# A change to a kernel

A Trainium2 kernel in Tile for eight cores. Each change is traced through the code before it is run; then its result is given, and at the end why.

## The reference

~~~python
import math
import jax, jax.numpy as jnp
from jax import lax
import numpy as np
D_MODEL = 1024
BATCH = 1
SEQ = 1024
DEPTH = 1
PLE_DIM = 256
ATTN_HEADS = 16
HEAD_DIM = 64
ATTN_WIDTH = ATTN_HEADS * HEAD_DIM
POOL_WINDOWS = (2, 4, 8, 16)
N_POOL_GROUPS = len(POOL_WINDOWS)
POOL_GROUP_DIM = 256
POOL_WIDTH = N_POOL_GROUPS * POOL_GROUP_DIM
MIX_WIDTH = ATTN_WIDTH + POOL_WIDTH
Q_BLOCK = 128
EPS = 1e-6
SPLIT_SIZES = (ATTN_WIDTH, ATTN_WIDTH, ATTN_WIDTH, ATTN_WIDTH, ATTN_HEADS, POOL_WIDTH, POOL_WIDTH)
IN_COLS = sum(SPLIT_SIZES)
SPLIT_POINTS = tuple(int(v) for v in np.cumsum(SPLIT_SIZES)[:-1])
kernel_name = "hymba_fox_pool_hybrid"
def rms_norm(x, g):
    xf = x.astype(jnp.float32)
    y = xf * lax.rsqrt(jnp.mean(xf * xf, axis=-1, keepdims=True) + EPS)
    return (y * g.astype(jnp.float32)).astype(x.dtype)
def multi_scale_pool(u, w_pool, pool_scale):
    B, S, _ = u.shape
    ug = u.reshape(B, S, N_POOL_GROUPS, POOL_GROUP_DIM).astype(jnp.float32)
    cs = jnp.cumsum(ug, axis=1)
    pos = jnp.arange(1, S + 1, dtype=jnp.float32)
    outs = []
    for g, w in enumerate(POOL_WINDOWS):
        c = cs[:, :, g]
        shifted = jnp.pad(c, ((0, 0), (w, 0), (0, 0)))[:, :S]
        count = jnp.minimum(pos, float(w))[None, :, None]
        outs.append((c - shifted) / count - ug[:, :, g])
    pooled = jnp.stack(outs, axis=2).astype(u.dtype)
    mixed = jnp.einsum('bsgc,gcd->bsgd', pooled, w_pool)
    return mixed.reshape(B, S, POOL_WIDTH) * pool_scale
def forgetting_attention(q, k, v, log_f):
    B, S, H, Dh = q.shape
    scale = 1.0 / math.sqrt(Dh)
    c = jnp.cumsum(log_f, axis=1).transpose(0, 2, 1)
    qh = q.transpose(0, 2, 1, 3)
    kh = k.transpose(0, 2, 1, 3)
    vh = v.transpose(0, 2, 1, 3)
    tri = jnp.tril(jnp.ones((Q_BLOCK, Q_BLOCK), dtype=bool))
    outs = []
    for i in range(S // Q_BLOCK):
        q0 = i * Q_BLOCK
        end = q0 + Q_BLOCK
        qb = qh[:, :, q0:end]
        kb = kh[:, :, :end]
        vb = vh[:, :, :end]
        s = jnp.einsum('bhqd,bhkd->bhqk', qb, kb,
                       preferred_element_type=jnp.float32) * scale
        s = s + c[:, :, q0:end, None] - c[:, :, None, :end]
        mask = jnp.concatenate([jnp.ones((Q_BLOCK, q0), dtype=bool), tri], axis=1)
        s = jnp.where(mask[None, None], s, -jnp.inf)
        pr = jax.nn.softmax(s, axis=-1)
        outs.append(jnp.einsum('bhqk,bhkd->bhqd', pr.astype(v.dtype), vb))
    o = jnp.concatenate(outs, axis=2)
    return o.transpose(0, 2, 1, 3)
def setup_float32(seed: int = 0) -> dict:
    key = jax.random.key(0)
    ks = jax.random.split(key, 12)
    f32 = jnp.float32
    x = jax.random.normal(ks[0], (BATCH, SEQ, D_MODEL), f32)
    p = jax.random.normal(ks[1], (DEPTH, BATCH, SEQ, PLE_DIM), f32)
    norm_pre = 1.0 + 0.05 * jax.random.normal(ks[2], (DEPTH, D_MODEL), f32)
    norm_post = 1.0 + 0.05 * jax.random.normal(ks[3], (DEPTH, D_MODEL), f32)
    w_in = jax.random.normal(ks[4], (DEPTH, D_MODEL, IN_COLS), f32) * D_MODEL ** -0.5
    b_f = 3.0 + 0.5 * jax.random.normal(ks[5], (DEPTH, ATTN_HEADS), f32)
    w_pool = jax.random.normal(ks[6], (DEPTH, N_POOL_GROUPS, POOL_GROUP_DIM, POOL_GROUP_DIM), f32) * POOL_GROUP_DIM ** -0.5
    pool_scale = 1.0 + 0.1 * jax.random.normal(ks[7], (DEPTH, POOL_WIDTH), f32)
    w_out = jax.random.normal(ks[8], (DEPTH, MIX_WIDTH, D_MODEL), f32) * MIX_WIDTH ** -0.5
    w_pg = jax.random.normal(ks[9], (DEPTH, D_MODEL, D_MODEL), f32) * D_MODEL ** -0.5
    w_pe = jax.random.normal(ks[10], (DEPTH, PLE_DIM, D_MODEL), f32) * (0.5 * PLE_DIM ** -0.5)
    return {"x": x, "p": p, "norm_pre": norm_pre, "norm_post": norm_post,
            "w_in": w_in, "b_f": b_f, "w_pool": w_pool, "pool_scale": pool_scale,
            "w_out": w_out, "w_pg": w_pg, "w_pe": w_pe}
def reference_float32(x, p, norm_pre, norm_post, w_in, b_f, w_pool, pool_scale, w_out, w_pg, w_pe):
    B, S, _ = x.shape
    h = x
    for i in range(DEPTH):
        hn = rms_norm(h, norm_pre[i])
        proj = hn @ w_in[i]
        q, k, v, z_attn, f_logit, u_pool, z_pool = jnp.split(proj, SPLIT_POINTS, axis=-1)
        log_f = jax.nn.log_sigmoid(f_logit.astype(jnp.float32) + b_f[i].astype(jnp.float32))
        attn = forgetting_attention(
            q.reshape(B, S, ATTN_HEADS, HEAD_DIM),
            k.reshape(B, S, ATTN_HEADS, HEAD_DIM),
            v.reshape(B, S, ATTN_HEADS, HEAD_DIM), log_f)
        attn = attn.reshape(B, S, ATTN_WIDTH) * jax.nn.silu(z_attn)
        pool = multi_scale_pool(u_pool, w_pool[i], pool_scale[i]) * jax.nn.silu(z_pool)
        mix = jnp.concatenate([attn, pool], axis=-1) @ w_out[i]
        h = h + rms_norm(mix, norm_post[i])
        gate = jax.nn.sigmoid(h @ w_pg[i])
        h = h + gate * (p[i] @ w_pe[i])
    return h
_drawn_inputs = setup_float32
def setup_float32(seed=0):
    import zlib
    import numpy as np
    out = dict(_drawn_inputs(seed))
    spreads = {}
    factors = {}
    for name, (base, spread) in spreads.items():
        noise = np.random.default_rng([zlib.crc32(name.encode()), seed]).standard_normal(out[name].shape)
        drawn = base * np.exp(spread * noise) if base else spread * noise
        out[name] = __import__('jax').numpy.asarray(drawn.astype(out[name].dtype))
    for name, factor in factors.items():
        out[name] = (out[name] * factor).astype(out[name].dtype)
    return out
def setup_inputs():
    return {k: jnp.asarray(v).astype(jnp.bfloat16) for k, v in setup_float32(0).items()}
def reference(**inputs):
    out = reference_float32(**{k: v.astype(jnp.float32) for k, v in inputs.items()})
    return jax.tree.map(lambda v: v.astype(jnp.bfloat16), out)
~~~

## The kernel

This version passes the check below. Parts that the changes do not touch are left out, as marked.

~~~python
import numpy as np
import ml_dtypes
import concourse.bass as bass
import concourse.tile as tile
from concourse import mybir
from concourse.libnrt import PhysicalAddress, get_dma_mask_from_physical, logical_to_physical_core_id
BF = mybir.dt.bfloat16
F32 = mybir.dt.float32
AF = mybir.ActivationFunctionType
OP = mybir.AluOpType
AX = mybir.AxisListType
ET = mybir.EngineType
GROUPS = [list(range(8))]
S = 1024
D = 1024
NEG = -1e30
ZMIN = -40.0
CH = (5, 3)
T0 = [sum(CH[:c]) for c in range(len(CH))]
RW = [16 * n for n in CH]
RO = [16 * t for t in T0]
LAST = len(CH) - 1
LOW, HIGH = 1e-25, 1e25
PRIO = [
# ... lines 25 to 45 left out
def input_shard_spec():
    ax = ("core_a", "core_b", "hbm")
    return {
        "b_f": (None, ax),
        "w_pool": (None, ("core_a", "core_b"), None, "hbm"),
        "pool_scale": (None, ax),
    }
# ... lines 53 to 73 left out
    def op(self, name, choices, r=(), w=(), bias=0):
        choices[0][2]()
class Plan:
    BANKS = 7
    LAT = {("PE", "PE"): 0, ("ACT", "ACT"): 150, ("DVE", "DVE"): 130}
    def __init__(self):
        self.ops = []
        self.writers = {}
        self.readers = {}
        self.at = {}
    def arrive(self, key, t):
        self.at[key] = t
    def op(self, name, choices, r=(), w=(), bias=0):
        deps = set()
        for k in list(r) + [k for k in w if k.startswith("B:")]:
            deps.update(self.writers.get(k, ()))
        i = len(self.ops)
        soft = set()
        for k in r:
            if k.startswith("B:"):
                soft.update(self.readers.get(k, ()))
                self.readers.setdefault(k, []).append(i)
        soft -= deps
        t0 = max([self.at.get(k, 0) for k in r], default=0)
        banks = [k for k in list(dict.fromkeys(list(r) + list(w))) if k.startswith("B:")]
        self.ops.append(dict(name=name, ch=choices, deps=deps | soft, soft=soft, t0=t0, banks=banks, bias=bias))
        for k in w:
            if k.startswith("B:"):
                self.writers[k] = [i]
            else:
                self.writers.setdefault(k, []).append(i)
        return i
    def lat(self, a, b):
        if (a, b) in self.LAT:
            return self.LAT[a, b]
        if a == "DMA":
            return 950
        if b == "DMA":
            return 450 if a == "POOL" else 1150
        return 260
    def prepare(self):
        ops = self.ops
        n = len(ops)
        self.succ = [[] for _ in range(n)]
        for i, o in enumerate(ops):
            for d in o["deps"]:
                self.succ[d].append(i)
        self.users = {}
        for i, o in enumerate(ops):
            for b in o["banks"]:
                self.users.setdefault(b, set()).add(i)
        self.base = [[(d, d in o["soft"]) for d in o["deps"]] for o in ops]
    def solve(self, extra):
        ops, succ = self.ops, self.succ
        n = len(ops)
        rank = [0.0] * n
        for i in range(n - 1, -1, -1):
            o = ops[i]
            e = o["ch"][0][0]
            best = 0
            for s in succ[i]:
                best = max(best, rank[s] + self.lat(e, ops[s]["ch"][0][0]))
            rank[i] = best + min(x[1] for x in o["ch"]) + o["bias"]
        rank = [r + x for r, x in zip(rank, extra)]
        left = {b: len(u) for b, u in self.users.items()}
        slots = [0.0] * self.BANKS
        held, free, end, eng_of = {}, {}, {}, {}
        ndep = [len(o["deps"]) for o in ops]
        ready = {i: {} for i in range(n) if ndep[i] == 0}
        order = []
        while ready:
            slots.sort()
            cands = []
            for i, dep_t in ready.items():
                o = ops[i]
                new = [b for b in o["banks"] if b not in held]
                if len(new) > len(slots):
                    continue
                tb = slots[len(new) - 1] if new else 0
                pick = None
                for (e, c, fn) in o["ch"]:
                    if e not in dep_t:
                        t = o["t0"]
                        for d, soft in self.base[i]:
                            t = max(t, end[d] + (0 if soft and eng_of[d] == e else self.lat(eng_of[d], e)))
                        dep_t[e] = t
                    t = max(dep_t[e], tb, free.get(e, 0))
                    if pick is None or t + c < pick[0] + pick[1]:
                        pick = (t, c, e, fn, i, new)
# ... lines 163 to 167 left out
            for b in new:
                slots.pop(0)
                held[b] = 0
            end[i] = t + c
            eng_of[i] = e
            free[e] = t + c
            for b in ops[i]["banks"]:
                held[b] = max(held[b], t + c)
                left[b] -= 1
# ... lines 177 to 179 left out
            for s in succ[i]:
                ndep[s] -= 1
                if ndep[s] == 0:
                    ready[s] = {}
            order.append((t, i, fn))
        assert len(order) == n, "cyclic plan"
        return max(end.values()), order, end, eng_of
    def place(self, prio):
        self.prepare()
        best = self.solve(prio)
        span, order, end, eng_of = best
        self.end = end
        self.span = span
        last = 1200.0
        idle = []
        for t, i, fn in sorted((x for x in order if eng_of[x[1]] == "PE"), key=lambda x: x[0]):
            m = int((t - last - 350) / 266)
            if m > 0:
                idle.append((last + 1, -1, lambda m=m: self.spin(m)))
            last = end[i]
        order = order + idle
        order.sort(key=lambda x: (x[0], x[1]))
        return order
def pe(*cols):
    return sum(max(27.0, c / 1.95 + 2.5) for c in cols)
def act_ps(n):
    return n / 1.2 + 52
def act_sb(n):
    return n / 1.2 + 94
def kernel(tc, ins, outs):
# ... lines 210 to 225 left out
    with tc.sbuf_pool(name="sb", bufs=1) as sb, tc.psum_pool(name="ps", bufs=1) as ps, \
            tc.manual_schedule(engines={ET.PE, ET.Activation, ET.DVE, ET.SP}):
        T, V, A, G = nc.tensor, nc.vector, nc.scalar, nc.gpsimd
        P = Plan()
        warm = ps.tile([128, 512], F32, name="warm", tag="w", bufs=1)
        wsrc = sb.tile([128, 512], BF, name="wsrc")
        V.memset(wsrc[:], 0.0)
        def spin(m):
            for _ in range(m):
                T.matmul(warm[:], wsrc[:, 0:128], wsrc[:], start=True, stop=True)
        P.spin = spin
        kept = {}
        def st(name, shape, dt=BF, **kw):
            if kw:
                return sb.tile(shape, dt, name=name, **kw)
            if name not in kept:
                kept[name] = sb.tile(shape, dt, name=name)
            return kept[name]
# ... lines 244 to 267 left out
        def win(lo, n):
            return w_in[:, :, bass.ds(lo, n)]
        def early_loads():
            ld.dma_start(out=xi[:], in_=x[bass.ds(pid * 128, 128), :])
            ld.dma_start(out=wu[:], in_=win(grp * 256 + 4112, 256))
            ld.dma_start(out=wpl[:], in_=w_pool)
            ld.dma_start(out=wq[:], in_=win(pid * 128, 128))
            ld.dma_start(out=wk[:], in_=win(pid * 128 + 1024, 128))
# ... lines 276 to 289 left out
            ld.dma_start(out=woa[:], in_=w_out[:, 0:8, :])
        def load_wpg(i):
            V.memset(wpg[0:1, 4 * i, 0:1], 0.0)
            ld.dma_start(out=wpg[:, 4 * i:4 * i + 4, :], in_=w_pg[:, 4 * i:4 * i + 4, :])
        for k, t in dict(xi=3870, xo=21000, consts=3000, g16=3300, wu=5700, wpl=6000, wq=7500, wk=8900, wvf=16700, bfb=16700,
                         tri=16900, wz=18400, wzp=19900, psc=19900, pools=20200, po=21000, wpe=22800, wob=29200,
                         woa=35500).items():
            P.arrive(k, t)
        eps = st("eps", [128, 1], F32)
        V.memset(eps[:], 1e-6)
        ones_f = st("ones_f", [128, 128], F32)
        V.memset(ones_f[:], 1.0)
        ones_b = st("ones_b", [128, 128])
        V.memset(ones_b[:], 1.0)
        c3 = st("c3", [128, 8, 128])
        V.memset(c3[:], 0.0)
        pfx = st("pfx", [128, 9, 2], F32)
        V.memset(pfx[:, 0:1, :], 0.0)
        qa = [st(f"qa{h}", [128, S]) for h in range(2)]
        ka = [st(f"ka{h}", [128, S]) for h in range(2)]
        vn = st("vn", [128, 8, 2, 65])
        V.memset(vn[:, :, :, 64:65], 1.0)
        for h in range(2):
            G.memset(ka[h][64:128, :], 0.0)
            G.memset(ka[h][96:99, :], -1.0)
            V.memset(qa[h][64:128, :], 1.0)
        B = {}
        def bank(key, shape, dt=F32):
            if key not in B:
                B[key] = ps.tile(shape, dt, name=key.replace(":", "_"), tag="b", bufs=7)
            return B[key]
        def evac(name, n, src, dst, r, w, scale=None, two=False, bias=0):
            def fa():
                A.activation(dst(), src(), AF.Copy, **({} if scale is None else dict(scale=scale)))
            def fv():
                if scale is None:
                    V.tensor_copy(dst(), src())
                else:
                    V.tensor_scalar(dst(), src(), scale, None, OP.mult)
            P.op(name, [("ACT", act_ps(n), fa), ("DVE", n / (1.92 if two else 0.96) + 65, fv)], r, w, bias)
        ssq = st("ssq", [128, 3], F32)
        lms = st("lms", [128, 1], F32)
        rs = st("rs", [128, 1], F32)
        xn = st("xn", [128, D])
        xown = st("xown", [128, 4, 2, 128])
        xall = st("xall", [128, 8192])
        xg = [xall[:, q * 2048:(q + 1) * 2048].rearrange("p (r k t) -> p r k t", r=8, k=2) for q in range(4)]
        land = xall[:].rearrange("p (r f) -> p r f", r=8)
        gT = st("gT", [128, 16], F32)
        xoT = st("xoT", [128, 8, 128])
        P.op("loads", [("SP", 10, early_loads)], (), ("early",))
        P.op("st0", [("ACT", 615, lambda: A.activation(xn[:, 0:512], xi[:, 0:512], AF.Square, accum_out=ssq[:, 0:1]))], ("xi",), ("ssq0",))
        P.op("st1", [("DVE", 600, lambda: V.scalar_tensor_tensor(xn[:, 512:1024], xi[:, 512:1024], 1.0, xi[:, 512:1024], OP.mult, OP.mult, accum_out=ssq[:, 1:2]))], ("xi",), ("ssq1",))
        P.op("st2", [("DVE", 70, lambda: V.tensor_tensor(ssq[:, 2:3], ssq[:, 0:1], ssq[:, 1:2], OP.add))], ("ssq0", "ssq1"), ("ssq2",))
        P.op("st3", [("ACT", 190, lambda: A.activation(lms[:], ssq[:, 2:3], AF.Ln, bias=eps[:], scale=1.0 / D))], ("ssq2",), ("lms",))
        P.op("st4", [("ACT", 94, lambda: A.activation(rs[:], lms[:], AF.Exp, scale=-0.5))], ("lms",), ("rs",))
        for q in range(2):
            P.op(f"xn{q}", [("DVE", 263, lambda q=q: V.tensor_scalar(xn[:, q * 512:(q + 1) * 512], xi[:, q * 512:(q + 1) * 512], rs[:], None, OP.mult))], ("rs",), (f"xn{q}",), 20000)
        P.op("gT0", [("PE", 60, lambda: T.transpose(bank("B:g", [128, 16], BF)[:], g16[:], ident[0:16, 0:16]))], ("g16", "consts"), ("B:g",), 20000)
        P.op("gT1", [("DVE", 80, lambda: V.tensor_copy(gT[:], B["B:g"][:]))], ("B:g",), ("gT",), 20000)
        def xtr(q):
            t = bank(f"B:x{q // 2}", [128, 4, 128], BF)
            for k in (2 * q, 2 * q + 1):
                T.transpose(t[:, k % 4, :], xn[:, k * 128:(k + 1) * 128], ident)
        for q in range(4):
            P.op(f"xtr{q}", [("PE", 115, lambda q=q: xtr(q))], (f"xn{q // 2}", "consts"), (f"B:x{q // 2}",), 20000)
        def xev(b):
            t = B[f"B:x{b}"]
            for k in range(4):
                if b == 0:
                    V.tensor_scalar(xown[:, k // 2, k % 2, :], t[:, k, :], gT[:, k:k + 1], None, OP.mult)
                else:
                    A.activation(xown[:, 2 + k // 2, k % 2, :], t[:, k, :], AF.Copy, scale=gT[:, 4 + k:5 + k])
        P.op("xev0", [("DVE", 768, lambda: xev(0))], ("B:x0", "gT"), ("xw0", "xw1"), 20000)
        P.op("xev1", [("ACT", 1004, lambda: xev(1))], ("B:x1", "gT"), ("xw2", "xw3"), 20000)
        def gather_x():
            with tc.collective(replica_groups=GROUPS, shared_outs=[xall[:]], sems=4) as cc:
                inc = [cc.remote_dma_broadcast_einops(xg[q].rearrange("p r k t -> p r (k t)"), xown[:, q, :, :].rearrange("p k t -> p (k t)"), remote_sem=cc.sems[q], repeat="R p f -> S p R f") for q in range(4)]
                for q in range(4):
                    cc.wait_inc(cc.sems[q], inc[q], acquire=[xg[q]])
        def hold():
            V.memset(wvf[0:1, 0, 0:1], 0.0)
            late_loads()
        P.op("hold", [("DVE", 10, hold)], ("xw0",), ("hold",), 20000)
        P.op("gx", [("POOL", 30, gather_x)], ("xw0", "xw1", "xw2", "xw3"), ("gx",), 20000)
        for q in range(4):
            P.op(f"gx{q}", [("DMA", 1456, lambda: None)], ("gx",), (f"xg{q}",), 20000)
        def xorig():
            t = bank("B:xo", [128, 8, 128], BF)
            for k in range(8):
                T.transpose(t[:, k, :], xo[:, k * 128:(k + 1) * 128], ident)
        P.op("xoT0", [("PE", 560, xorig)], ("xo", "consts"), ("B:xo",))
        evac("xoT1", 1024, lambda: B["B:xo"][:], lambda: xoT[:], ("B:xo",), ("xoT",), two=True)
        def tok(q, kk, c):
            return xg[q][:, 4 * c:4 * c + 4, kk, :]
        def tile_of(q, kk, i):
            return xg[q][:, i, kk, :]
        def projT(nm, w, c):
            key = f"B:{nm}{c}"
            def f(q):
                t = bank(key, [128, 512])
                for kk in range(2):
                    T.matmul(t[:], w[:, 2 * q + kk, :], tok(q, kk, c), start=q == 0 and kk == 0, stop=q == 3 and kk == 1)
            for q in range(4):
                P.op(f"{nm}{c}_{q}", [("PE", pe(512, 512), lambda q=q: f(q))], (f"xg{q}", "w" + nm), (key, "xgr"))
            return key
        def g_q(c):
            key = projT("q", wq, c)
            cs = slice(c * 512, (c + 1) * 512)
            for h in range(2):
                evac(f"qe{h}{c}", 512, lambda h=h: B[key][64 * h:64 * h + 64, :], lambda h=h: qa[h][0:64, cs], (key,), (f"qa{h}{c}",), scale=0.125)
        def g_k(c):
            key = projT("k", wk, c)
            cs = slice(c * 512, (c + 1) * 512)
            for h in range(2):
                evac(f"ke{h}{c}", 512, lambda h=h: B[key][64 * h:64 * h + 64, :], lambda h=h: ka[h][0:64, cs], (key,), (f"ka{h}{c}",))
        fl = st("fl", [128, 8, 2], F32)
        def g_vf(c):
            for jj in range(2):
                i = 4 * c + 2 * jj
                key = f"B:v{i}"
                def f(j, i=i, key=key):
                    t = bank(key, [128, 2, 256])
                    for k in range(8):
                        T.matmul(t[:, j, 0:130], tile_of(k // 2, k % 2, i + j), wvf[:, k, :], start=k == 0, stop=k == 7)
                for j in range(2):
                    P.op(f"v{i + j}", [("PE", pe(*[130] * 8), lambda j=j, f=f: f(j))], tuple(f"xg{q}" for q in range(4)) + ("wvf",), (key, "xgr"))
                P.op(f"fl{i}", [("DVE", 73, lambda i=i, key=key: V.tensor_tensor(fl[:, i:i + 2, :], B[key][:, :, 128:130], bfb[:, None, :].broadcast_to([128, 2, 2]), OP.add))], (key, "bfb"), (f"fl{c}",), 500)
                evac(f"ve{i}", 256, lambda key=key: B[key][:, :, 0:128].rearrange("p j (h d) -> p j h d", h=2), lambda i=i: vn[:, i:i + 2, :, 0:64], (key,), (f"vn{c}",))
        def gate(c):
            ts = slice(4 * c, 4 * c + 4)
            fv = fl[:, ts, :].rearrange("p t h -> p (t h)")
            ab, ef, lf, nca, r1, r2 = (st(f"{n}{c}", [128, 8], F32) for n in ("ab", "ef", "lf", "nca", "r1_", "r2_"))
            logf = st(f"logf{c}", [128, 4, 2], F32)
            v3 = lambda t: t[:].rearrange("p (t h) -> p t h", h=2)
            cv = c3[:, ts, 64:128].rearrange("p t (h w) -> p t h w", h=2)
            def d(nm, fn, r, w, eng="DVE", cost=75):
                P.op(f"g{nm}{c}", [(eng, cost, fn)], r, w, 300)
            k = lambda n: f"{n}{c}"
            d("a", lambda: V.scalar_tensor_tensor(ab[:], fv, -1.0, fv, OP.mult, OP.max), (k("fl"),), (k("ab"),))
            d("b", lambda: A.activation(ef[:], ab[:], AF.Exp, scale=-1.0), (k("ab"),), (k("ef"),), "ACT", 100)
            d("c", lambda: A.activation(lf[:], ef[:], AF.Ln, bias=1.0), (k("ef"),), (k("lf"),), "ACT", 100)
            d("d", lambda: V.scalar_tensor_tensor(logf[:].rearrange("p t h -> p (t h)"), fv, 0.0, lf[:], OP.min, OP.subtract), (k("fl"), k("lf")), (k("logf"),))
            def pre():
                for t in range(4):
                    V.tensor_tensor(pfx[:, 4 * c + t + 1, :], pfx[:, 4 * c + t, :], logf[:, t, :], OP.add)
            d("e", pre, (k("logf"),) + (("pfx0",) if c else ()), (k("pfx"),), cost=680)
            def cum():
                t = bank(f"B:c{c}", [128, 4, 2])
                T.matmul(t[:], tri[:], logf[:], start=True, stop=False)
                T.matmul(t[:], ones_f[:], pfx[:, ts, :], start=False, stop=True)
            d("f", cum, (k("logf"), k("pfx"), "tri"), (f"B:c{c}",), "PE", 500)
            d("g", lambda: V.tensor_scalar(v3(nca), B[f"B:c{c}"][:], -1.0, None, OP.mult), (f"B:c{c}",), (k("nca"),))
            d("h", lambda: V.tensor_copy(cv[:, :, :, 0], v3(nca)), (k("nca"),), (k("c3a"),))
            d("i", lambda: V.tensor_tensor(v3(r1), v3(nca), cv[:, :, :, 0], OP.subtract), (k("nca"), k("c3a")), (k("r1"),))
            d("j", lambda: V.tensor_copy(cv[:, :, :, 1], v3(r1)), (k("r1"),), (k("c3b"),))
            d("k", lambda: V.tensor_tensor(v3(r2), v3(r1), cv[:, :, :, 1], OP.subtract), (k("r1"), k("c3b")), (k("r2"),))
            d("l", lambda: V.tensor_copy(cv[:, :, :, 2], v3(r2)), (k("r2"),), (k("c3c"),))
            def rows():
                t = bank(f"B:ct{c}", [128, 512])
                for j in range(4):
                    T.matmul(t[:, j * 128:(j + 1) * 128], c3[:, 4 * c + j, :], ident, start=True, stop=True)
            d("m", rows, (k("c3a"), k("c3b"), k("c3c")), (f"B:ct{c}",), "PE", pe(128, 128, 128, 128))
            for h in range(2):
                evac(f"ct{h}{c}", 512, lambda h=h: B[f"B:ct{c}"][64 + 32 * h:67 + 32 * h, :], lambda h=h: ka[h][64:67, c * 512:(c + 1) * 512], (f"B:ct{c}",), (f"ka{h}{c}",))
                evac(f"cu{h}{c}", 512, lambda h=h: B[f"B:ct{c}"][64 + 32 * h:67 + 32 * h, :], lambda h=h: qa[h][96:99, c * 512:(c + 1) * 512], (f"B:ct{c}",), (f"qa{h}{c}",))
        rsum = st("rsum", [128, 2, 8], F32)
        attn_n = st("attn_n", [128, 8, 128])
        groups = []
        for c, n in enumerate(CH):
            for a in range(2):
                lo, hi = max(T0[c], 4 * a), min(T0[c] + n, 4 * a + 4)
                if lo < hi:
                    groups.append((lo, hi, c))
        def weigh(i, h, c, src):
            t = bank(f"B:o{h}{c}", [128, CH[c], 65])
            for kb in range(i + 1):
                T.matmul(t[:, i - T0[c], :], src(kb), vn[:, kb, h, :], start=kb == 0, stop=kb == i)
        def scores(h, lo, hi, c):
            units = []
            for kb in list(range(lo)) + [lo + d for d in (0, 1, 3, 2) if lo + d < hi]:
                w = 128 * (hi - max(lo, kb))
                for u in units:
                    if u[1] + w <= 512 and (kb < lo) == (u[0][0][0] < lo):
                        u[0].append((kb, u[1], w))
                        u[1] += w
                        break
                else:
                    units.append([[(kb, 0, w)], w])
            where = {}
            for n, (blocks, width) in enumerate(units):
                key = f"B:s_{h}_{lo}_{n}"
                pt = st(f"pt{h}{lo}_{n}", [128, width])
                def f(blocks=blocks, key=key):
                    t = bank(key, [128, 512])
                    for kb, o, w in blocks:
                        q0 = max(lo, kb)
                        T.matmul(t[:, o:o + w], ka[h][:, kb * 128:(kb + 1) * 128], qa[h][:, q0 * 128:hi * 128], start=True, stop=kb < lo)
                        if kb >= lo:
                            T.matmul(t[:, o:o + 128], ident, maskt, start=False, stop=True)
                P.op(f"s_{h}_{lo}_{n}", [("PE", pe(*[x for kb, o, w in blocks for x in ([w] if kb < lo else [w, 128])]), f)],
                     (f"qa{h}{lo // 4}",) + tuple({f"ka{h}{kb // 4}" for kb, o, w in blocks}), (key,))
                P.op(f"e_{h}_{lo}_{n}", [("ACT", act_ps(width), lambda pt=pt, key=key, width=width: A.activation(pt[:], B[key][:, 0:width], AF.Exp))], (key,), (f"pt{h}{lo}_{n}",))
                for kb, o, w in blocks:
                    where[kb] = (n, pt, o - 128 * (max(lo, kb) - lo))
            for i in range(lo, hi):
                def src(kb, i=i):
                    n, pt, o = where[kb]
                    return pt[:, o + (i - lo) * 128:o + (i - lo + 1) * 128]
                P.op(f"pv{h}{i}", [("PE", pe(*[65] * (i + 1)), lambda i=i, src=src: weigh(i, h, c, src))], tuple({f"pt{h}{lo}_{where[kb][0]}" for kb in range(i + 1)}) + tuple(f"vn{a}" for a in range(i // 4 + 1)), (f"B:o{h}{c}",))
        def true_max(h, i, c):
            n = (i + 1) * 128
            pn, pt = xn, xi
            ng = st("ng", [128, 2], F32)
            ts = []
            for lo in range(0, n, 512):
                hi = min(n, lo + 512)
                t = ps.tile([128, 512], F32, name="sn", tag="b", bufs=7)
                T.matmul(t[:, 0:hi - lo], qa[h][:, i * 128:(i + 1) * 128], ka[h][:, lo:hi], start=True, stop=hi < n)
                if hi == n:
                    T.matmul(t[:, hi - lo - 128:hi - lo], ident, po[:, 0:128], start=False, stop=True)
# ... lines 511 to 516 left out
            tp = ps.tile([128, 8, 128], BF, name="tn", tag="b", bufs=7)
# ... lines 518 to 524 left out
        def sigm(nm, src, key, n=512, done=()):
            zb = st(f"zb{nm}", [128, 512], tag="zb", bufs=3)
            e = st(f"ez{nm}", [128, 512], F32, tag="ez", bufs=2)
            s = st(f"sg{nm}", [128, 512], tag="sg", bufs=3)
            P.op(f"zb{nm}", [("DVE", n / 0.96 + 65, lambda: V.tensor_scalar(zb[:, 0:n], src(), ZMIN, None, OP.max))], (key,), (f"zb{nm}",))
            P.op(f"ez{nm}", [("ACT", act_sb(n), lambda: A.activation(e[:, 0:n], zb[:, 0:n], AF.Exp, scale=-1.0))], (f"zb{nm}",), (f"ez{nm}",))
            P.op(f"lz{nm}", [("ACT", act_sb(n), lambda: A.activation(e[:, 0:n], e[:, 0:n], AF.Ln, bias=1.0))], (f"ez{nm}",), (f"lz{nm}",))
            P.op(f"sg{nm}", [("ACT", act_sb(n), lambda: A.activation(s[:, 0:n], e[:, 0:n], AF.Exp, scale=-1.0))], (f"lz{nm}",), (f"sg{nm}",) + done)
            return zb, s
        sz = st("sz", [128, 8, 128])
        szp = st("szp", [128, S])
        def g_z(c):
            key = f"B:z{c}"
            def f(j):
                t = bank(key, [128, 4, 128])
                for k in range(8):
                    T.matmul(t[:, j, :], tile_of(k // 2, k % 2, 4 * c + j), wz[:, k, :], start=k == 0, stop=k == 7)
            for j in range(4):
                P.op(f"z{c}{j}", [("PE", pe(*[128] * 8), lambda j=j: f(j))], tuple(f"xg{q}" for q in range(4)) + ("wz",), (key, "xgr"))
            zb, sg = sigm(f"a{c}", lambda: B[key][:].rearrange("p j c -> p (j c)"), key)
            P.op(f"sza{c}", [("DVE", 335, lambda: V.tensor_tensor(sz[:, 4 * c:4 * c + 4, :].rearrange("p j c -> p (j c)"), zb[:], sg[:], OP.mult))], (f"zba{c}", f"sga{c}"), (f"sz{c}",))
        def g_zp(c):
            key = projT("zp", wzp, c)
            zb, s = sigm(f"p{c}", lambda: B[key][:], key)
            P.op(f"szp{c}", [("DVE", 663, lambda: V.scalar_tensor_tensor(szp[:, 512 * c:512 * c + 512], zb[:], psc[:], s[:], OP.mult, OP.mult))], (f"zbp{c}", f"sgp{c}", "psc"), (f"szp{c}",))
        def finish(h, c):
            n = CH[c]
            ts = slice(T0[c], T0[c] + n)
            hc = slice(64 * h, 64 * h + 64)
            w = st(f"w{h}{c}", [128, 8, 64], F32, tag="w", bufs=2)
            P.op(f"rc{h}{c}", [("DVE", 110, lambda: V.reciprocal(rsum[:, h, ts], B[f"B:o{h}{c}"][:, :, 64]))], (f"B:o{h}{c}",), (f"rc{h}{c}",))
            P.op(f"w{h}{c}", [("DVE", n * 64 / 0.96 + 68, lambda: V.tensor_tensor(w[:, 0:n, :], sz[:, ts, hc], rsum[:, h, ts].unsqueeze(2).broadcast_to([128, n, 64]), OP.mult))], (f"rc{h}{c}",) + tuple(f"sz{a}" for a in halves(c)), (f"w{h}{c}",))
            P.op(f"at{h}{c}", [("DVE", n * 64 / 0.96 + 68, lambda: V.tensor_tensor(attn_n[:, ts, hc], B[f"B:o{h}{c}"][:, :, 0:64], w[:, 0:n, :], OP.mult))], (f"B:o{h}{c}", f"w{h}{c}"), (f"an{c}",), 1500 * (1 - h))
        def halves(c):
            return sorted({t // 4 for t in range(T0[c], T0[c] + CH[c])})
        def turn(c):
            n = CH[c]
            def f():
                t = bank(f"B:at{c}", [128, n, 128], BF)
                for j in range(n):
                    T.transpose(t[:, j, :], attn_n[:, T0[c] + j, :], ident)
            P.op(f"att{c}", [("PE", pe(*[128] * n), f)], (f"an{c}",), (f"B:at{c}",))
            evac(f"ate{c}", n * 128, lambda: B[f"B:at{c}"][:].rearrange("p j t -> p (j t)"), lambda: flat(attn[c]), (f"B:at{c}",), (f"attn{c}",), two=True)
        wut = st("wut", [128, 2, 8, 128])
        wpp = st("wpp", [128, 8, 128])
        up = st("up", [128, 8, 128])
        def g_fold():
            for m in range(2):
                key = f"B:wu{m}"
                def f(q, m=m, key=key):
                    t = bank(key, [128, 8, 128], BF)
                    for k in range(4 * q, 4 * q + 4):
                        T.transpose(t[:, k, :], wu[:, k, m * 128:(m + 1) * 128], ident)
                for q in range(2):
                    P.op(f"wut{m}{q}", [("PE", pe(*[128] * 4), lambda q=q, f=f: f(q))], ("wu", "consts", "xw0"), (key,))
                evac(f"wue{m}", 1024, lambda key=key: B[key][:], lambda m=m: wut[:, m, :, :], (key,), ("wut",), two=True)
            for q in range(2):
                key = f"B:wp{q}"
                def f(q=q, key=key):
                    t = bank(key, [128, 4, 128])
                    for k in range(4):
                        for m in range(2):
                            T.matmul(t[:, k, :], wut[:, m, 4 * q + k, :], wpl[:, m, :], start=m == 0, stop=m == 1)
                P.op(f"wpp{q}", [("PE", pe(*[128] * 8), f)], ("wut", "wpl"), (key,))
                evac(f"wpe{q}", 512, lambda key=key: B[key][:], lambda q=q: wpp[:, 4 * q:4 * q + 4, :], (key,), ("wpp",))
        def g_u(c):
            key = f"B:u{c}"
            def f(j):
                t = bank(key, [128, 4, 128])
                for k in range(8):
                    T.matmul(t[:, j, :], tile_of(k // 2, k % 2, 4 * c + j), wpp[:, k, :], start=k == 0, stop=k == 7)
            for j in range(4):
                P.op(f"u{c}{j}", [("PE", pe(*[128] * 8), lambda j=j: f(j))], tuple(f"xg{q}" for q in range(4)) + ("wpp",), (key, "xgr"))
            evac(f"ue{c}", 512, lambda: B[key][:], lambda: up[:, 4 * c:4 * c + 4, :], (key,), (f"up{c}",))
        def g_pool(c):
            key = f"B:pl{c}"
            def f():
                t2 = bank(key, [128, 512])
                for j in range(4):
                    i = 4 * c + j
                    js = slice(j * 128, (j + 1) * 128)
                    T.matmul(t2[:, js], up[:, i, :], pools[:, 0:128] if i == 0 else pools[:, 128:256], start=True, stop=i == 0)
                    if i > 0:
                        T.matmul(t2[:, js], up[:, i - 1, :], pools[:, 256:384], start=False, stop=True)
            P.op(f"pl{c}", [("PE", pe(*[128] * 8), f)], ("up0", f"up{c}", "pools"), (key,))
            for a in range(len(CH)):
                lo, hi = max(T0[a], 4 * c), min(T0[a] + CH[a], 4 * c + 4)
# ... lines 612 to 615 left out
        def a2a(nm, dst, src, r):
            def f():
                with tc.collective(replica_groups=GROUPS, shared_outs=[dst[:]], sems=1) as cc:
                    inc = cc.remote_dma_broadcast_einops(dst[:], src[:], remote_sem=cc.sems[0], rearrange="R p S f -> S p R f")
                    cc.wait_inc(cc.sems[0], inc, acquire=[dst[:]])
            P.op(f"a2a{nm}", [("POOL", 30, f)], r, (f"snd{nm}",))
            P.op(f"lat{nm}", [("DMA", 364, lambda: None)], (f"snd{nm}",), (nm,))
        pT = st("pT", [128, 2, 128])
        pe2 = st("pe2", [128, 8, 128])
        def g_pe():
            def f():
                t = bank("B:pt", [128, 2, 128], BF)
                for k in range(2):
                    T.transpose(t[:, k, :], po[:, k * 128:(k + 1) * 128], ident)
            P.op("ptr", [("PE", pe(128, 128), f)], ("po", "consts"), ("B:pt",))
            evac("pte", 256, lambda: B["B:pt"][:], lambda: pT[:], ("B:pt",), ("pT",), two=True)
            for n in range(2):
                key = f"B:pe{n}"
                def f(n=n, key=key):
                    t = bank(key, [128, 4, 128])
                    for d in range(4):
                        for k in range(2):
                            T.matmul(t[:, d, :], wpe[:, k, (4 * n + d) * 128:(4 * n + d + 1) * 128], pT[:, k, :], start=k == 0, stop=k == 1)
                P.op(f"pem{n}", [("PE", pe(*[128] * 8), f)], ("pT", "wpe"), (key,))
                evac(f"pee{n}", 512, lambda key=key: B[key][:], lambda n=n: pe2[:, 4 * n:4 * n + 4, :], (key,), ("pe2",), scale=0.5)
        def tail(c, redo=False):
            n = RW[c]
# ... lines 643 to 646 left out
            def mixp(src, half, g, d0):
                t = bank(f"B:mix{c}{g}", [128, 4, n])
                for d in (d0, d0 + 1):
                    for r in range(8):
                        T.matmul(t[:, d, :], (woa, wob)[half][:, r, (4 * g + d) * 128:(4 * g + d + 1) * 128], src[:, r, :],
                                 start=half == 1 and r == 0 and d == 0, stop=half == 0 and r == 7 and d == 3)
            for half, src, nm, wn in ((1, pall[c], f"pall{c}", "wob"), (0, aall[c], f"aall{c}", "woa")):
                for g in range(2):
                    for d0 in (0, 2):
                        P.op(f"mx{half}{c}{g}{d0}", [("PE", pe(*[n] * 16), lambda d0=d0, g=g, half=half, src=src: mixp(src, half, g, d0))], (nm, wn), (f"B:mix{c}{g}",), 200 * (1 - g))
            sq, t1, t2, hT, gt, fT, th = (st(f"{nm}{c}", [128, 8, n]) for nm in ("sq", "t1", "t2", "hT", "gt", "fT", "th"))
            rv = st(f"rv{c}", [128, n])
# ... lines 659 to 663 left out
            def ssum(g):
                t = bank(f"B:ss{c}", [128, n])
                for d in range(4 * g, 4 * g + 4):
                    T.matmul(t[:], ones_b[:], sq[:, d, :], start=d == 0, stop=d == 7)
            for g in range(2):
                P.op(f"ss{c}{g}", [("PE", pe(*[n] * 4), lambda g=g: ssum(g))], (f"sq{c}{g}",), (f"B:ss{c}",))
            P.op(f"lv{c}", [("ACT", act_ps(n), lambda: A.activation(lv[:], B[f"B:ss{c}"][:], AF.Ln, bias=eps[:], scale=1.0 / D))], (f"B:ss{c}",), (f"lv{c}",))
            def rsq():
                A.activation(rv[:], lv[:], AF.Exp, scale=-0.5)
                if c == LAST:
                    A.preload_act_table_set("exp_and_others")
            P.op(f"rv{c}", [("ACT", act_sb(n), rsq)], (f"lv{c}",) + (("sgd",) if c == LAST else ()), (f"rv{c}",))
            for g in range(2):
                P.op(f"t2{c}{g}", [("DVE", two, lambda g=g: V.tensor_tensor(t2[:, hs[g], :], t1[:, hs[g], :], rv[:, None, :].broadcast_to([128, 4, n]), OP.mult))], (f"t1{c}{g}", f"rv{c}"), (f"t2{c}{g}",))
                P.op(f"hT{c}{g}", [("DVE", two, lambda g=g: V.tensor_tensor(hT[:, hs[g], :], t2[:, hs[g], :], xoT[:, hs[g], own], OP.add))], (f"t2{c}{g}", "xoT"), (f"hT{c}{g}",))
            def pgm(g, kh):
                t = bank(f"B:pg{c}{g}", [128, 4, n])
                for d in range(4):
                    for k in range(4 * kh, 4 * kh + 4):
                        T.matmul(t[:, d, :], wpg[:, k, (4 * g + d) * 128:(4 * g + d + 1) * 128], hT[:, k, :], start=k == 0 and d == 0, stop=k == 7 and d == 3)
            for g in range(2):
                for kh in range(2):
                    P.op(f"pg{c}{g}{kh}", [("PE", pe(*[n] * 16), lambda g=g, kh=kh: pgm(g, kh))], (f"hT{c}{kh}", "wpg"), (f"B:pg{c}{g}",), 200 * (1 - g))
            for g in range(2):
                gk = f"B:pg{c}{g}"
                pe_c = pe2[:, hs[g], own]
                if c < LAST:
                    zb, s = sigm(f"g{c}{g}", lambda gk=gk: B[gk][:].rearrange("p d t -> p (d t)"), gk, 4 * n, ("sgd",))
                    P.op(f"gt{c}{g}", [("DVE", one, lambda g=g, s=s, pe_c=pe_c: V.scalar_tensor_tensor(gt[:, hs[g], :], s[:, 0:4 * n].rearrange("p (d t) -> p d t", d=4), 2.0, pe_c, OP.mult, OP.mult))], (f"sgg{c}{g}", "pe2"), (f"gt{c}{g}",))
                else:
                    P.op(f"th{g}", [("ACT", act_ps(4 * n), lambda g=g, gk=gk: A.activation(th[:, hs[g], :], B[gk][:], AF.Tanh, scale=0.5))], (gk,), (f"th{g}",))
                    P.op(f"gt{c}{g}", [("DVE", one, lambda g=g, pe_c=pe_c: V.scalar_tensor_tensor(gt[:, hs[g], :], th[:, hs[g], :], 1.0, pe_c, OP.add, OP.mult))], (f"th{g}", "pe2"), (f"gt{c}{g}",))
                P.op(f"fT{c}{g}", [("DVE", two, lambda g=g: V.tensor_tensor(fT[:, hs[g], :], gt[:, hs[g], :], hT[:, hs[g], :], OP.add))], (f"gt{c}{g}", f"hT{c}{g}"), (f"fT{c}{g}",))
                def back(g=g):
                    t = bank(f"B:f{c}{g}", [128, 4, 128], BF)
                    for d in range(4):
                        T.transpose(t[0:n, d, :], fT[:, 4 * g + d, :], ident)
                P.op(f"ft{c}{g}", [("PE", pe(*[128] * 4), back)], (f"fT{c}{g}",), (f"B:f{c}{g}",))
                evac(f"fe{c}{g}", 512, lambda g=g: B[f"B:f{c}{g}"][0:n, :, :].rearrange("p d e -> p (d e)"), lambda g=g: fin[:, 512 * g:512 * g + 512], (f"B:f{c}{g}",), (f"fin{c}",), two=True)
            def give():
                dst = land[own]
                o3 = out[128 * T0[c]:128 * (T0[c] + CH[c]), :].rearrange("(r t) f -> t r f", t=n)
                hf = [slice(0, 512), slice(512, 1024)]
                if c < LAST or redo:
                    with tc.collective(replica_groups=GROUPS, shared_outs=[dst], sems=1) as cc:
                        inc = cc.remote_dma_broadcast_einops(dst, fin[:], remote_sem=cc.sems[0], repeat="R p f -> S p R f")
                        cc.wait_inc(cc.sems[0], inc, acquire=[dst])
                    for h in range(2):
                        nc.sync.dma_start(out=o3[:, 4 * h:4 * h + 4, :], in_=dst[:, 4 * h:4 * h + 4, :])
                    return
                with tc.collective(replica_groups=GROUPS, shared_outs=[dst], sems=2, stream="home") as cc:
                    for arm in tc.SwitchCoreId([ET.Pool], n=128):
                        r = arm.logical % 8
                        def phys(k):
                            return logical_to_physical_core_id(arm.logical - r + k, arm.node_id_4)
                        if r:
                            pa = PhysicalAddress.from_phys(phys(0), node_id=arm.node_id_4)
                            for h in range(2):
                                cc.remote_dma(dst[:, r, hf[h]], fin[:, hf[h]], remote_sem=cc.sems[h], pid=pa.pnc, routing_id=pa.rid,
                                              dma_engine_mask=get_dma_mask_from_physical(phys(r), phys(0)))
                        else:
                            cc.wait_entry_barrier(synchronizes=[dst])
                            m = sum(get_dma_mask_from_physical(phys(k), phys(0)).bit_count() for k in range(1, 8))
                            for h in range(2):
                                cc.wait_inc(cc.sems[h], m, acquire=[dst[:, :, hf[h]]])
                for h in range(2):
                    nc.sync.dma_start(out=o3[:, 0, hf[h]], in_=fin[:, hf[h]])
                    nc.sync.dma_start(out=o3[:, 1:8, hf[h]], in_=dst[:, 1:8, hf[h]])
            P.op(f"give{c}", [("POOL", 30, give)], (f"fin{c}", "xgr") + ((f"fin{c - 1}",) if c else ()), (f"give{c}",))
            P.op(f"snd{c}", [("DMA", 300 if c == LAST else n * 45.5, lambda: None)], (f"give{c}",), (f"snd{c}",))
            P.op(f"iss{c}", [("SP", 1100 if c < LAST else 950, lambda: None)], (f"snd{c}",), (f"iss{c}",))
            for h in range(2):
                P.op(f"out{c}{h}", [("DMA", 24.6 * n, lambda: None)], (f"iss{c}",), (f"out{c}",), 15000 * (1 - c))
        flag = st("flag", [1, 1], mybir.dt.int32)
        def verdict():
            fit, both, fits, total = st("fit", [128, 16], F32), st("both", [128, 16], F32), st("fits", [128, 1], F32), st("total", [1, 1], F32)
            every = st("every", [128, 8, 1], F32)
            r2 = rsum[:].rearrange("p h t -> p (h t)")
            def judge():
                V.tensor_scalar(fit[:], r2, HIGH, None, OP.is_le)
                V.scalar_tensor_tensor(both[:], r2, LOW, fit[:], OP.is_ge, OP.mult, accum_out=fits[:])
            def share():
                with tc.collective(replica_groups=GROUPS, shared_outs=[every[:]], sems=1) as cc:
                    inc = cc.remote_dma_broadcast_einops(every[:], fits[:], remote_sem=cc.sems[0], repeat="R p f -> S p R f")
                    cc.wait_inc(cc.sems[0], inc, acquire=[every[:]])
            def count():
                T.matmul(bank("B:ok", [128, 8])[0:1, :], ones_f[:, 0:1], every[:].rearrange("p r o -> p (r o)"), start=True, stop=True)
            def decide():
                V.tensor_reduce(total[:], B["B:ok"][0:1, :], AX.X, OP.add)
                V.tensor_scalar(flag[:], total[:], 128 * 16 * 8 - 0.5, None, OP.is_lt)
            P.op("judge", [("DVE", 200, judge)], tuple(f"rc{h}{c}" for h in range(2) for c in range(len(CH))), ("fits",))
            P.op("share", [("POOL", 30, share)], ("fits", f"sndaall{LAST}"), ("share",))
            P.op("shared", [("DMA", 364, lambda: None)], ("share",), ("every",))
            P.op("count", [("PE", 140, count)], ("every",), ("B:ok",))
            P.op("decide", [("DVE", 200, decide)], ("B:ok",), ("flag",))
        g_fold()
        for c in range(2):
            g_q(c)
            g_k(c)
            g_vf(c)
            gate(c)
        for c in range(2):
            for h in range(2):
                for lo, hi, a in groups:
                    if lo // 4 == c:
                        scores(h, lo, hi, a)
            g_zp(c)
            g_u(c)
            g_pool(c)
            g_z(c)
        for c in range(len(CH)):
            a2a(f"pall{c}", pall[c], poolT[c], (f"poolT{c}",))
            if c == 0:
                P.op("wpg0", [("DVE", 10, lambda: load_wpg(0))], ("poolT0",), ("wpg0",))
                P.op("wpgd0", [("DMA", 3144, lambda: None)], ("wpg0",), ("wpg",))
            for h in range(2):
                finish(h, c)
            turn(c)
            a2a(f"aall{c}", aall[c], attn[c], (f"attn{c}", f"sndpall{c}"))
            if c == 0:
                P.op("wpg1", [("DVE", 10, lambda: load_wpg(1))], ("attn0", "wpg0"), ("wpg1",))
                P.op("wpgd1", [("DMA", 3144, lambda: None)], ("wpg1",), ("wpg",))
        g_pe()
        for c in range(len(CH)):
            tail(c)
        verdict()
        order = P.place(PRIO)
        for t, i, fn in order:
            fn()
        bad = nc.values_load(flag[0:1, 0:1], min_val=0, max_val=1)
        with tc.If(bad > 0):
            P = Now()
            B.clear()
            nc.sync.dma_start(out=po[:, 0:128], in_=maskn_d[:, :])
            for c in range(len(CH)):
                for h in range(2):
                    for i in range(T0[c], T0[c] + CH[c]):
                        true_max(h, i, c)
                    finish(h, c)
                turn(c)
                a2a(f"aall{c}", aall[c], attn[c], ())
                tail(c, True)
~~~

## The check

Each version is built for the chip and then run in the instruction-level simulator with its race detector on. The run must end, and the outputs must be finite and agree with the reference within bounds. A version can fail by a data race, a semaphore race, a deadlock, NaN or inf, wrong values, a read of memory that it has not written, or a refusal by the build. The simulator fills memory that was never written with NaN and refuses most reads of bytes that still belong to an earlier tile. Tile gives a tile its slot at its first write; tiles of one tag take their slots in the order in which the code first writes them, while other ready work may be reordered; a deadlock over slots is found when the kernel is built.

## Change 1, to the kernel above

~~~diff
--- before.py
+++ after.py
@@ -397,7 +397,7 @@
             key = projT("q", wq, c)
             cs = slice(c * 512, (c + 1) * 512)
             for h in range(2):
-                evac(f"qe{h}{c}", 512, lambda h=h: B[key][64 * h:64 * h + 64, :], lambda h=h: qa[h][0:64, cs], (key,), (f"qa{h}{c}",), scale=0.125)
+                evac(f"qe{h}{c}", 512, lambda h=h: B[key][64 * h:64 * h + 64, :], lambda h=h: qa[h][0:64, cs], (key,), (f"qa{h}{c}",), scale=12.5)
         def g_k(c):
             key = projT("k", wk, c)
             cs = slice(c * 512, (c + 1) * 512)
~~~

### Trace

1. The diff has one hunk. In `g_q`, the `scale` passed to `evac` for `qe{h}{c}` goes from 0.125 to 12.5. It touches the values written to `qa[h][0:64, cs]`, for h = 0, 1 and c = 0, 1. Banks `B:q0` and `B:q1`, plan keys, shapes, semaphores and tags are unchanged.

2. Is the operand legal, and does order change? `evac` emits either `A.activation(dst(), src(), AF.Copy, scale=scale)` or `V.tensor_scalar(dst(), src(), scale, None, OP.mult)`. Both take an fp32 immediate and a PSUM source, and write bf16 to SBUF. The cost given to the plan, `act_ps(n)` or `n/0.96+65`, does not contain the scale, so order, bank allocation and waits are those of before. Races, deadlock, space and unwritten reads gain no new cause.

3. What does the number mean? The reference uses `scale = 1.0 / math.sqrt(Dh)` with Dh = 64, so 1/8 = 0.125. For 12.5 to be right, a factor 0.01 would be needed downstream. `g_k` evacuates with no scale. `scores` does `T.matmul(t[:, o:o + w], ka[h]..., qa[h]..., start=True, ...)`, and `A.activation(pt[:], B[key][:, 0:width], AF.Exp)` has no scale. No compensation appears, so the content part of each score is 100 times too large. Rows 64 to 66 of `ka` (against ones) and rows 96 to 98 of `qa` (against -1) carry the gate sums, and keep their size.

4. How large are the scores? The normalised x has entries near 1, and `w_in` is drawn with spread D_MODEL^-0.5, so q and k entries have spread near 1. A 64-long dot product has spread near 8. At 0.125 a score has spread near 1; at 12.5 it has spread near 100. Gate sums are mild: `b_f` is near 3, so a mean step is about -0.07, and 128 keys cost about 9.

5. First trip of `scores`, lo = 0, hi = 4, kb = 0, w = 512: queries 0 to 511 meet keys 0 to 127. Masked upper entries get about -1e30 and go to 0. The rest have spread near 100. An fp32 exp overflows above about 88.7, which roughly a fifth of nearby pairs exceed. The ScalarE page says internal compute is fp32 and that an exp table has saturation at its range ends; bf16 has the same exponent range, so `pt` receives inf, or at best a saturated huge value. In a middle group (lo = 5, hi = 8, c = 1) and in the last blocks, a query sees hundreds of keys, so almost every row contains such a score.

6. What follows in `weigh`? `T.matmul(t[:, i - T0[c], :], src(kb), vn[:, kb, h, :], ...)` multiplies inf by v of either sign. Two infinite weights with opposite v give inf - inf, a NaN; column 64 of ones gives inf. In `finish`, `V.reciprocal(rsum[...], B[...][:, :, 64])` gives 0, `w` becomes 0, and `at{h}{c}` multiplies an infinite or NaN output by 0, giving NaN in `attn_n`. The products with `woa` spread it. With `give`, the first pass can even store it in `out`.

7. Does the guard catch this in time? `judge` requires `r2` at most HIGH = 1e25 and at least LOW = 1e-25. A reciprocal of 0 misses LOW, the count falls under 16383.5, `flag` is 1 and `tc.If(bad > 0)` runs. But that block comes after the complete planned order, so the first `AF.Exp` has already overflowed. The guard detects the event and does not prevent it.

8. Could the second pass still give right results? `true_max` (partly left out) reads the same `qa[h]` and `ka[h]`, through `T.matmul(t[:, 0:hi - lo], qa[h]..., ka[h]..., ...)`. The block has no printed rewrite of `qa`. Subtracting a row maximum can make values finite, but the softmax would still be at 100 times the proper sharpness: nearly one-hot rows in place of averages. `rms_norm` of the mix removes a common size, not this change of content. Even with full recovery from inf, the outputs are therefore wrong.

9. Weighing: the certain defect is the hundredfold score. Its earliest symptom is inf from `e_{h}_{lo}_{n}`, then NaN in `attn_n`, on every schedule. Wrong finite values come second, should non-finite intermediates be tolerated and the guarded pass overwrite `out`. No race, hang or refusal is expected. The forecast is failure by inf or NaN on the way.

Verdict before the run: it produces NaN or inf (chance of passing: 2 in 100).

### Result

The version produced NaN or inf.

~~~text
concourse.bass_interp.WorkerFailure: Worker process crashed during simulation: 1 (exit code 1), 2 (exit code 1), 3 (exit code 1), 4 (exit code 1), 5 (exit code 1), 6 (exit code 1), 7 (exit code 1), 8 (exit code 1)
Worker 1 raised bass_rust.NonfiniteError: dt.float32@B_s_0_4_0_715_set:[[512, 128], [1, 512]]_acted has 9007 nonfinite elements, 13.74359130859375%
(The other workers' errors are in this exception's `raised`, and on stderr.)
~~~

## Trying a fix

Steps 3 and 5 found it: with 12.5 and unscaled k, `AF.Exp` on worker 1's bank `B_s_0_4_0` (h=0, lo=4, unit 0; keys 0 to 511) gives 9007 nonfinite of 65536 elements. `g_k` must supply 0.01; scaling in `AF.Exp` would shrink gate and mask terms too.

~~~diff
--- before.py
+++ after.py
@@ -403,5 +403,5 @@
             cs = slice(c * 512, (c + 1) * 512)
             for h in range(2):
-                evac(f"ke{h}{c}", 512, lambda h=h: B[key][64 * h:64 * h + 64, :], lambda h=h: ka[h][0:64, cs], (key,), (f"ka{h}{c}",))
+                evac(f"ke{h}{c}", 512, lambda h=h: B[key][64 * h:64 * h + 64, :], lambda h=h: ka[h][0:64, cs], (key,), (f"ka{h}{c}",), scale=0.01)
         fl = st("fl", [128, 8, 2], F32)
         def g_vf(c):
~~~

Since 12.5 * 0.01 = 0.125, content scores return to spread near 1, while the gate rows 64 to 66 and 96 to 98 stay untouched. `true_max` reads the same `qa` and `ka`, so it agrees too. Rounding to bf16 is relative, and values near 0.01 are far from underflow. The operand form matches that of `qe`, and plan costs, banks and semaphores do not change. The remaining risk is slightly different rounding against the bounds, which is small. Chance of passing: 96 in 100.

The patched version passed the check.

The run confirms that 12.5 on q with 0.01 on k passes; it was not run on a chip. The patch cures the fault, adds no order and gives up no overlap, but apart from rounding the content score is again 0.125 times the dot product, so only the factor's place differs. "`g_k` must supply 0.01" is too strong: 0.125 in `g_q` meets the same product. No further place needs mending.

## Why change 1 failed

The reference sets the rule: `1.0 / math.sqrt(Dh)` fixes the product of the factors on q and k. Before the change, 0.125 on q and none on k kept content scores near spread 1, which protected an `AF.Exp` that subtracts no maximum. A chip would be harmed too: whether its exp table gives inf or a saturated value, the content scores are 100 times too large and the weights are wrong. That is not run.

The trace in hindsight. The forecast was right. Step 3 decided it, and step 5 carried it to the unshifted Exp. The failing run settles step 5's doubt for the simulator: the Exp gave nonfinite values. The patched version passed with the factor 0.01 that step 3 named.

Step 5 is false in "a middle group (lo = 5, hi = 8, c = 1)". That is the last of three groups; the middle one is (4, 5, 0), which the message names.

The estimate of a fifth was for nearby pairs; the unit named, with more distant keys, shows 13.74%. The NaN of step 6 and the second pass of steps 7 and 8 were not reached in the failing run, so they are not tested. Step 8 rests partly on the left-out lines of `true_max`.

To carry over. When a scale on the query evacuation changes, look for a compensating factor in the key, the score matmul and the Exp, then compare the new score spread with about 88.7 if the Exp subtracts no maximum. A fallback pass placed after that Exp does not prevent its overflow, and one that reads the same query and key does not correct a wrong factor.
